# A change to a kernel

A Trainium2 kernel in Tile. Each change is traced through the code before it is run; then its result is given, and at the end why.

## The inputs

From the reference program:

~~~python
D_MODEL = 1024
BATCH = 1
SEQ = 256
DEPTH = 2
N_MIXERS = 4
RMS_EPS = 1e-6
D_FF = ((8 * D_MODEL // 3 + 255) // 256) * 256
DA_HEAD_DIM = 64
DA_HEADS = D_MODEL // (2 * DA_HEAD_DIM)
DA_QBLOCK = 128
RT_HEADS = 4
RT_KEY_DIM = D_MODEL // RT_HEADS
RT_VAL_DIM = 2 * RT_KEY_DIM
RT_CHUNK = 128
SG_WIDTH = 3 * D_MODEL
SG_GROUPS = 8
SG_CHUNK = 128
LRU_WIDTH = ((4 * D_MODEL // 3 + 255) // 256) * 256
LRU_BLOCK = 128
LRU_BLOCKS = LRU_WIDTH // LRU_BLOCK
CONV_WIDTH = 4
RG_C = 8.0
kernel_name = "hybrid_interleaved_macaron_trunk"
~~~

The reference program's inputs, by name, type and shape:

~~~text
x: float32 [1, 256, 1024]
ffn1_norm: float32 [2, 1024]
ffn1_w_in: float32 [2, 1024, 5632]
ffn1_w_out: float32 [2, 2816, 1024]
mix_norm: float32 [2, 1024]
ffn2_norm: float32 [2, 1024]
ffn2_w_in: float32 [2, 1024, 5632]
ffn2_w_out: float32 [2, 2816, 1024]
da_w_in: float32 [1, 1024, 3072]
da_q_gain: float32 [1, 64]
da_k_gain: float32 [1, 64]
da_lambda: float32 [1, 4, 64]
da_subln: float32 [1, 128]
da_w_out: float32 [1, 1024, 1024]
rt_w_in: float32 [1, 1024, 6144]
rt_subln: float32 [1, 4, 512]
rt_w_out: float32 [1, 2048, 1024]
sg_w_in: float32 [0, 1024, 6144]
sg_v_gain: float32 [0, 3072]
sg_w_s: float32 [0, 8, 128, 128]
sg_b_s: float32 [0, 8, 128]
sg_w_out: float32 [0, 3072, 1024]
lr_w_in: float32 [0, 1024, 3072]
lr_conv_w: float32 [0, 4, 1536]
lr_conv_b: float32 [0, 1536]
lr_w_a: float32 [0, 12, 128, 128]
lr_b_a: float32 [0, 1536]
lr_w_x: float32 [0, 12, 128, 128]
lr_b_x: float32 [0, 1536]
lr_lambda: float32 [0, 1536]
lr_w_out: float32 [0, 1536, 1024]
~~~

## The kernel

This version passes the check below.

~~~python
import math
from contextlib import ExitStack
import numpy as np
import concourse.bass as bass
import concourse.tile as tile
from concourse import mybir
from concourse.masks import make_identity
from concourse._compat import with_exitstack
F32 = mybir.dt.float32
F32R = mybir.dt.float32r
BF16 = mybir.dt.bfloat16
AF = mybir.ActivationFunctionType
ALU = mybir.AluOpType
AX = mybir.AxisListType
P = 128
D = 1024
T = 256
NT = T // P
KD = D // P
FF = 2816
EPS = 1e-6
DA_H = 8
DH = 64
RT_H = 4
DV = 512
LAM_INIT = 0.8 - 0.6 * math.exp(0.0)
FAR = 1e30
ROOT_D = 32.0
TAIL = 2
C_DIST = 0
C_DEC = 384
C_END = C_DEC + RT_H * 384
def constants():
    c = np.zeros((P, C_END), np.float32)
    p = np.arange(P)[:, None]
    k = np.arange(T)[None, :]
    for off, n, q0 in ((0, P, 0), (P, T, P)):
        d = (q0 + p) - k[:, :n]
        c[:, C_DIST + off : C_DIST + off + n] = np.where(d >= 0, d, FAR)
    for h in range(RT_H):
        log_g = math.log(1.0 - 2.0 ** (-5.0 - h))
        d = k - p
        dec = np.where(d >= 0, np.exp(np.maximum(d, 0) * log_g), 0.0) / 16.0
        at = C_DEC + h * 384
        c[:, at : at + T] = dec
        c[:, at + T : at + 384] = dec[:, :P]
    return c
class Flow:
    SOON = 300
    def __init__(self):
        self.now, self.tasks, self.n = 0.0, [], 0
        self.urgent, self.idle = 0, lambda: None
        self.free = {"DVE": 0.0, "ACT": 0.0}
    def spawn(self, gen):
        task = {"gen": gen, "due": self.now, "done": False, "n": self.n}
        self.n += 1
        self.tasks.append(task)
        self.step(task)
        return task
    def step(self, task):
        try:
            task["due"] = self.now + next(task["gen"])
        except StopIteration:
            task["done"] = True
            self.tasks.remove(task)
    def tick(self, ns):
        self.now += ns
        while due := [t for t in self.tasks if t["due"] <= self.now]:
            self.step(min(due, key=lambda t: (t["due"], t["n"])))
        if not self.urgent:
            self.idle()
    def wait(self, until):
        while self.now < until:
            self.tick(min(200, until - self.now))
    def join(self, *tasks):
        for task in tasks:
            while not task["done"]:
                self.step(task)
    def charge(self, engine, ns):
        self.free[engine] = max(self.now, self.free[engine]) + ns
    def behind(self, engine, until):
        self.free[engine] = max(self.free[engine], until)
    def soon(self, at, by=0):
        return at <= self.now + self.SOON + by
class Timed:
    def __init__(self, flow, key, engine, fixed, each):
        self.flow, self.key, self.engine, self.fixed, self.each = flow, key, engine, fixed, each
    def __getattr__(self, name):
        issue = getattr(self.engine, name)
        def call(*args, **kw):
            n = max(math.prod(x.shape[1:]) for x in args if hasattr(x, "shape"))
            self.flow.charge(self.key, self.fixed + self.each * n)
            return issue(*args, **kw)
        return call
class Weights:
    RAW, PARTS = 6, 4
    def __init__(self, nc, vec, sca, pool, flow):
        self.nc, self.vec, self.sca, self.pool, self.flow = nc, vec, sca, pool, flow
        self.loads, self.specs = [], []
        self.raws, self.ready, self.parts, self.ends = [], [], [], []
        self.live = self.taken = self.freed = self.lent = 0
        self.landed = 0.0
        self.todo, self.rounded = [], []
        flow.idle = self.paced
    def add(self, src, shape, pieces=1, then=None):
        self.loads.append((src, shape, pieces, then))
        return len(self.loads) - 1
    def part(self, raw, pieces=1, first=None, then=None, frees=None):
        self.specs.append((raw, pieces, first, then, (raw,) if frees is None else frees))
    def cols(self, w, c0, n, k0=0, nk=KD, pieces=1):
        src = w[k0 * P : (k0 + nk) * P, c0 : c0 + n].rearrange("(k p) c -> p k c", p=P)
        self.part(self.add([src], [nk, n], pieces), pieces)
    def pair(self, w, c0, c1, n, k0, nk, pieces=1, then=None):
        src = [
            w[k0 * P : (k0 + nk) * P, c : c + n].rearrange("(k p) c -> p k c", p=P) for c in (c0, c1)
        ]
        return self.add(src, [nk, 2 * n], pieces, then)
    def rows(self, w, k0):
        src = w[k0 * P : (k0 + 2) * P, :].rearrange("(k p) c -> p k c", p=P)
        self.part(self.add([src], [2, w.shape[1]]))
    def seven(self, w, ci, cj, n):
        b22 = self.pair(w, *cj, n, 4, 4)
        b12 = self.pair(w, *cj, n, 0, 4, then=(b22 + 1, b22))
        b11 = self.pair(w, *ci, n, 0, 4)
        b21 = self.pair(w, *ci, n, 4, 4)
        self.part(b11, then=(b11, b12), frees=())
        yield
        self.part(b12, frees=())
        yield
        self.part(b21, frees=())
        yield
        self.part(b11, frees=())
        yield
        self.part(b12, first=(b12, b11, b21, ALU.add), frees=(b12, b21))
        yield
        self.part(b11, first=(b11, b11, b22, ALU.subtract))
        yield
        self.part(b22)
        yield
    def load(self, most=1000):
        while len(self.raws) < min(len(self.loads), most) and self.live < self.RAW - self.lent:
            i = len(self.raws)
            parts, shape, pieces, then = self.loads[i]
            raw = self.pool.tile([P] + shape, F32, tag="raw", name=f"raw{i}", bufs=self.RAW)
            n = shape[0] // pieces
            c = shape[-1] // len(parts)
            for k in range(0, shape[0], n):
                for j, part in enumerate(parts):
                    self.nc.sync.dma_start(
                        raw[:, k : k + n, j * c : (j + 1) * c], part[:, k : k + n, :]
                    )
            self.landed = max(self.landed, self.flow.now + 2000) + 1.5 * math.prod(shape)
            self.raws.append(raw)
            self.ready.append(self.landed)
            self.live += 1
            if then:
                self.dma_sum(*then)
    def dma_sum(self, to, by):
        self.nc.gpsimd.dma_start(self.raws[to], self.raws[by], accum_op=ALU.add)
        self.ready[to] = max(self.ready[to], self.ready[by], self.flow.now) + 9000
    def lend(self, name, dtype, shape):
        self.lent += 1
        return self.pool.tile([P] + shape, dtype, tag="raw", name=name, bufs=self.RAW)
    def give_back(self):
        self.lent -= 1
    def haste(self):
        return 2000 * max(0, 3 - (len(self.parts) - len(self.rounded) - self.taken))
    def can_round(self, forced=False):
        if self.todo:
            return True
        i = len(self.parts)
        if i >= min(len(self.specs), self.freed + self.PARTS):
            return False
        self.load()
        raw, _, first, _, _ = self.specs[i]
        need = [raw] if first is None else [raw, *first[1:3]]
        if max(need) >= len(self.raws):
            return False
        return forced or (
            all(self.flow.soon(self.ready[n]) for n in need)
            and (first is None or self.flow.soon(self.flow.free["DVE"], self.haste()))
        )
    def round(self):
        flow = self.flow
        if not self.todo:
            i = len(self.parts)
            raw, pieces, first, _, _ = self.specs[i]
            if first is not None:
                to, a, b, op = first
                flow.behind("DVE", max(self.ready[a], self.ready[b]))
                self.vec.tensor_tensor(self.raws[to], self.raws[a], self.raws[b], op)
                self.ready[to] = flow.free["DVE"]
            shape = self.loads[raw][1]
            hi = self.pool.tile([P] + shape, F32R, tag="hi", name=f"hi{i}", bufs=self.PARTS)
            lo = self.pool.tile([P] + shape, F32R, tag="lo", name=f"lo{i}", bufs=self.PARTS)
            n = shape[0] // pieces
            self.todo = [(i, slice(k, k + n)) for k in range(0, shape[0], n)]
            self.parts.append((hi, lo))
            self.ends.append(0)
        i, ks = self.todo.pop(0)
        raw = self.specs[i][0]
        flow.behind("ACT", self.ready[raw])
        self.sca.copy(self.parts[i][0][:, ks, :], self.raws[raw][:, ks, :])
        self.rounded.append((i, ks, not self.todo, flow.free["ACT"]))
    def remain(self):
        i, ks, last, end = self.rounded.pop(0)
        hi, lo = self.parts[i]
        raw, _, _, then, frees = self.specs[i]
        self.flow.behind("DVE", end)
        self.vec.tensor_tensor(
            lo[:, ks, :], self.raws[raw][:, ks, :], hi[:, ks, :], ALU.subtract
        )
        if last:
            self.ends[i] = self.flow.free["DVE"]
            if then:
                self.ready[then[0]] = max(self.ready[then[0]], self.ends[i])
                self.dma_sum(*then)
            for raw in frees:
                self.raws[raw] = None
                self.live -= 1
            self.load()
    def paced(self):
        flow = self.flow
        while True:
            by = self.haste()
            if self.rounded and flow.soon(self.rounded[0][3]) and flow.soon(flow.free["DVE"], by):
                self.remain()
            elif len(self.rounded) < 2 and flow.soon(flow.free["ACT"], by) and self.can_round():
                self.round()
            else:
                return
    def take(self):
        i = self.taken
        while len(self.ends) <= i or not self.ends[i]:
            if len(self.parts) > i and not (self.todo and self.todo[0][0] == i):
                self.remain()
            else:
                assert self.can_round(True)
                self.round()
        self.taken += 1
        self.flow.wait(self.ends[i] - 400)
        return self.parts[i]
    def free(self, n=1):
        self.freed += n
def issued(tc):
    return tc.nc.cur_bb.bb.instructions
def keep_order(tc, start, *engines):
    before = {}
    dep = mybir.DependencyInfo(mybir.DependencyClass.NoSync, mybir.DependencyReason.DATA)
    for ins in issued(tc)[start:]:
        if engines and ins.engine not in engines:
            continue
        if ins.engine in before:
            tc.add_manual_dep(ins, before[ins.engine], dep, reason="order")
        before[ins.engine] = ins.name
@with_exitstack
def trunk_kernel(ctx: ExitStack, tc: tile.TileContext, io, out: bass.AP):
    nc = tc.nc
    const = ctx.enter_context(tc.tile_pool(name="const", bufs=1))
    wpool = ctx.enter_context(tc.tile_pool(name="wpool", bufs=4))
    act = ctx.enter_context(tc.tile_pool(name="act", bufs=1))
    blkp = ctx.enter_context(tc.tile_pool(name="blkp", bufs=9))
    work = ctx.enter_context(tc.tile_pool(name="work", bufs=2))
    small = ctx.enter_context(tc.tile_pool(name="small", bufs=4))
    psum = ctx.enter_context(tc.tile_pool(name="psum", bufs=8, space=bass.MemoryType.PSUM))
    flow = Flow()
    vec = Timed(flow, "DVE", nc.vector, 160, 1.04)
    sca = Timed(flow, "ACT", nc.scalar, 190, 0.85)
    wts = Weights(nc, vec, sca, wpool, flow)
    def bank(name):
        return psum.tile([P, 512], F32, tag="ps", name=name)
    def blk(name, dtype, shape):
        return blkp.tile([P] + shape, dtype, tag="blk", name=name)
    h = [act.tile([P, D], F32, tag=f"h{t}", name=f"h{t}") for t in range(NT)]
    def load_x(t):
        for n in range(2):
            ns = slice(n * 512, (n + 1) * 512)
            nc.sync.dma_start(h[t][:, ns], io["x"][0, t * P : (t + 1) * P, ns])
    g_row = blk("g_row", F32, [D])[0:1, :]
    nc.sync.dma_start(g_row, io["ffn1_norm"][0:1, :])
    load_x(0)
    ident = const.tile([P, P], F32, name="ident")
    make_identity(nc, ident)
    half = const.tile([P, 8], F32, name="half")
    vec.memset(half, -0.5)
    ones = const.tile([1, P], F32, name="ones")
    vec.memset(ones, 1.0)
    PAIRS = {"a": (2, 3), "b": (5, 6), "c": (8, 9)}
    ITEMS = (
        "u0 u1 a a o0 a a o1 a u4 a o2 a b b o3 b b o4 b u7 b o5 b c c o6 c c o7 c c u10 c o8"
    ).split()
    def plan_ffn(w_in, w_out):
        first = not wts.specs
        cols = lambda j: (j * 256, FF + j * 256)
        pairs = {p: wts.seven(w_in, cols(i), cols(j), 256) for p, (i, j) in PAIRS.items()}
        for item in ITEMS:
            if item in pairs:
                next(pairs[item])
                continue
            j = int(item[1:])
            if item[0] == "u":
                for i in range(2):
                    pieces = (4, 2)[i] if first and j == 0 else 1
                    wts.part(wts.pair(w_in, *cols(j), 256, 4 * i, 4, pieces), pieces)
            else:
                wts.rows(w_out, 2 * j)
        for c in range(FF // 256 - TAIL, FF // 256):
            wts.rows(w_out, 2 * c)
    def plan_tokens(w, c0):
        for i in range(2):
            wts.cols(w, c0, 512, 4 * i, 4)
    plan_ffn(io["ffn1_w_in"][0], io["ffn1_w_out"][0])
    w = io["da_w_in"][0]
    for c0 in (0, D, 512, D + 512, 2 * D, 2 * D + 512):
        plan_tokens(w, c0)
    for c in range(KD // 2):
        wts.rows(io["da_w_out"][0], 2 * c)
    plan_ffn(io["ffn2_w_in"][0], io["ffn2_w_out"][0])
    plan_ffn(io["ffn1_w_in"][1], io["ffn1_w_out"][1])
    w = io["rt_w_in"][0]
    for hd in range(RT_H):
        plan_tokens(w, 2 * D + hd * DV)
        wts.cols(w, hd * 256, 256)
        wts.cols(w, D + hd * 256, 256)
        plan_tokens(w, 2 * D + RT_H * DV + hd * DV)
    for c in range(RT_H * DV // 256):
        wts.rows(io["rt_w_out"][0], 2 * c)
    plan_ffn(io["ffn2_w_in"][1], io["ffn2_w_out"][1])
    def mm(ps, lhsT, rhs, start, stop, more=False):
        nc.tensor.matmul(ps, lhsT=lhsT, rhs=rhs, start=start, stop=stop, skip_group_check=more)
        flow.tick(7 + rhs.free_size() / 2.4 if lhsT.dtype == F32R else 7 + rhs.free_size() / 0.6)
    xn = [None]
    def mm_tokens(ps, t, part, k0, nk, first, last):
        hi, lo = part
        for k in range(nk):
            xh = xn[0][:, k0 + k, t * P : (t + 1) * P]
            xl = xn[0][:, k0 + k, T + t * P : T + (t + 1) * P]
            mm(ps, xh, hi[:, k, :], first and k == 0, False)
            mm(ps, xl, hi[:, k, :], False, False)
            mm(ps, xh, lo[:, k, :], False, last and k == nk - 1)
    def mm_product(ps, left, part, more=False):
        hi, lo = part
        for k in range(KD // 2):
            lh, ll = left(k)
            mm(ps, lh, hi[:, k, :], k == 0 and not more, False, more)
            mm(ps, ll, hi[:, k, :], False, False, more)
            mm(ps, lh, lo[:, k, :], False, k == KD // 2 - 1, more)
        wts.free()
    def mm_cols(ps, part, c):
        hi, lo = part
        cs = slice(c * P, (c + 1) * P)
        for k in range(KD):
            both = [
                (ps, hi[:, k, cs], xn[0][:, k, :], k == 0, k == KD - 1),
                (ps[:, :T], lo[:, k, cs], xn[0][:, k, :T], False, False),
            ]
            for args in reversed(both) if k == KD - 1 else both:
                mm(*args)
    def transposes(name, src, n):
        pt = bank(name)
        for j in range(n):
            nc.tensor.transpose(pt[:, j * P : (j + 1) * P], src[:, j * P : (j + 1) * P], ident)
        flow.now += 115 * n
        return pt
    def proj_tokens(each, before=(None, None)):
        ws = [wts.take() for _ in range(2)]
        for t in range(NT):
            if before[t] is not None:
                flow.join(before[t])
            ps = bank(f"pj{flow.n}_{t}")
            for i, part in enumerate(ws):
                mm_tokens(ps, t, part, 4 * i, 4, i == 0, i == 1)
                if t == NT - 1:
                    wts.free()
            each(t, ps)
    def split_to(hi, lo, src):
        sca.copy(hi, src)
        flow.behind("DVE", flow.free["ACT"])
        vec.tensor_tensor(lo, src, hi, ALU.subtract)
    def sum_halves(out_ap, ps, name):
        rest = work.tile([P, T], F32, tag="hh", name=f"rest_{name}", bufs=4)
        sca.copy(rest, ps[:, T:])
        flow.behind("DVE", flow.free["ACT"])
        vec.tensor_tensor(out_ap, ps[:, :T], rest, ALU.add)
    def load_gain(src, scale=1.0, n=D, tag="gain"):
        g = work.tile([P, n], F32, tag=tag, name=f"g{flow.n}_{src.tensor.name}", bufs=1)
        nc.sync.dma_start(g, src.partition_broadcast(P))
        if scale != 1.0:
            vec.tensor_scalar_mul(g, g, scale)
        return g
    ssp = {}
    def square_half(t, n, name):
        if n == 0:
            ssp[t] = small.tile([P, 2], F32, tag=f"ssp{t}", name=f"ssp_{name}{t}", bufs=2)
        junk = work.tile([P, 512], BF16, tag="junk", name=f"junk_{name}{t}{n}", bufs=1)
        sca.activation(
            junk,
            h[t][:, n * 512 : (n + 1) * 512],
            AF.Square,
            scale=1.0 / ROOT_D,
            accum_out=ssp[t][:, n : n + 1],
        )
    def inv_rms(ss_ap, n, name):
        r = small.tile([P, n], F32, tag=f"r{n}", name=f"r_{name}")
        nc.gpsimd.tensor_tensor(r, ss_ap, half[:, :n], ALU.pow)
        return r
    def new_xn(name):
        return act.tile([P, KD, 2 * T], F32R, tag="xn", name=f"xn_{name}")
    xs = {}
    def norm_transpose(t, dst, gain, name, sums=None):
        v = small.tile([P, 1], F32, tag="ssv", name=f"v_{name}{t}")
        vec.tensor_scalar(v, ssp[t][:, 0:1], ssp[t][:, 1:2], EPS, ALU.add, ALU.add)
        r = inv_rms(v, 1, f"{name}{t}")
        x = xs[t] = blk(f"xs_{name}{t}", F32, [2, 512])
        for n in range(2):
            sl = slice(n * 512, (n + 1) * 512)
            vec.scalar_tensor_tensor(x[:, n, :], h[t][:, sl], r, gain[n], ALU.mult, ALU.mult)
        yield 3200
        for n in range(2):
            pt = transposes(f"pt_{name}{t}{n}", x[:, n, :], 4)
            split_to(
                dst[:, n * 4 : n * 4 + 4, t * P : (t + 1) * P],
                dst[:, n * 4 : n * 4 + 4, T + t * P : T + (t + 1) * P],
                pt.rearrange("p (k c) -> p k c", c=P),
            )
            if n == 0:
                yield 600
        if t == NT - 1:
            flow.urgent -= 1
            if sums is not None:
                sums.append(flow.spawn(sums_transpose(sums, name)))
    def sums_transpose(sums, name):
        x0, x1 = xs[0], xs[1]
        yield 500
        ab = blk(f"ab_{name}", F32, [2, 512])
        cd = blk(f"cd_{name}", F32, [2, 512])
        vec.tensor_tensor(ab[:, 0, :], x1[:, 1, :], x1[:, 0, :], ALU.subtract)
        vec.scalar_tensor_tensor(
            ab[:, 1, :], ab[:, 0, :], -1.0, x0[:, 0, :], ALU.mult, ALU.subtract
        )
        vec.tensor_tensor(cd[:, 0, :], x0[:, 0, :], x1[:, 0, :], ALU.subtract)
        vec.scalar_tensor_tensor(
            cd[:, 1, :], x0[:, 1, :], -1.0, ab[:, 1, :], ALU.mult, ALU.subtract
        )
        for i, src in ((2, cd), (1, ab), (0, ab), (3, cd)):
            yield max(1000, flow.free["DVE"] - flow.now + 500)
            pt = transposes(f"ps_{name}{i}", src[:, i % 2, :], 4)
            s = blk(f"sum_{name}{i}", F32R, [2, 4, P])
            split_to(s[:, 0], s[:, 1], pt.rearrange("p (k c) -> p k c", c=P))
            sums[i] = s
    class OutProj:
        def __init__(self, nk, src, coef, name, gain, last=False, sums=None):
            self.nk, self.src, self.coef, self.name = nk, src, coef, name
            self.gain, self.last, self.sums = gain, last, sums
            self.ys = None
        def mms(self, t, c0, n, c, part):
            hi, lo = part
            y = self.ys[t, c0 // 512][:, c0 % 512 : c0 % 512 + n]
            for k in range(2):
                kk = 2 * c + k
                ah, al = self.src(kk)
                ah, al = ah[:, t * P : (t + 1) * P], al[:, t * P : (t + 1) * P]
                cs = slice(c0, c0 + n)
                more = self.last and (t, c0 // 512) == (NT - 1, 1)
                mm(y, ah, hi[:, k, cs], kk == 0, False, more)
                mm(y, al, hi[:, k, cs], False, False, more)
                mm(y, ah, lo[:, k, cs], False, kk == self.nk - 1, more)
        def chunk(self, c):
            if self.ys is None:
                self.ys = {
                    (t, i): bank(f"y_{self.name}{t}{i}") for t in range(NT) for i in range(2)
                }
            part = wts.take()
            for t in range(NT):
                for i in range(2):
                    self.mms(t, i * 512, 512, c, part)
            wts.free()
        def finish(self):
            name, last = self.name, self.last
            pieces = [[(0, 512), (512, 512)] for _ in range(NT)]
            if last:
                pieces[-1][1:] = [(512, 256), (768, 256)]
            tails = [wts.take() for _ in range(TAIL)]
            tasks = []
            if not last:
                xn[0] = new_xn(name)
            for t in range(NT):
                for c0, n in pieces[t]:
                    if not last and (t, c0) == (0, 512):
                        flow.urgent += 1
                    for i, part in enumerate(tails):
                        self.mms(t, c0, n, self.nk // 2 - TAIL + i, part)
                        if t == NT - 1 and c0 + n == D:
                            wts.free()
                    cs = slice(c0, c0 + n)
                    y = self.ys[t, c0 // 512][:, c0 % 512 : c0 % 512 + n]
                    vec.scalar_tensor_tensor(
                        h[t][:, cs], y, self.coef, h[t][:, cs], ALU.mult, ALU.add
                    )
                    if last:
                        nc.sync.dma_start(out[0, t * P : (t + 1) * P, cs], h[t][:, cs])
                    else:
                        square_half(t, c0 // 512, name)
                if not last:
                    halves = [self.gain[:, :512], self.gain[:, 512:]]
                    tasks.append(
                        flow.spawn(norm_transpose(t, xn[0], halves, name, self.sums))
                    )
            return tasks
    def out_proj(nk, src, coef, name, gain, sums=None):
        y = OutProj(nk, src, coef, name, gain, sums=sums)
        for c in range(nk // 2 - TAIL):
            y.chunk(c)
        return y.finish()
    def new_sums():
        return [None] * 4
    def ffn(name, before, sums, next_gain, next_sums=None, last=False):
        hT, done, ends = {}, {}, {}
        def gate(tag, src, sign=1.0):
            s = work.tile([P, 256], F32, tag="s", name=f"s_{tag}")
            sca.activation(s, src[:, :256], AF.Silu, scale=sign)
            flow.behind("DVE", flow.free["ACT"])
            g = work.tile([P, 256], F32, tag="hh", name=f"g_{tag}", bufs=4)
            if sign == 1.0:
                vec.tensor_tensor(g, src[:, 256:], s, ALU.mult)
            else:
                vec.scalar_tensor_tensor(g, src[:, 256:], sign, s, ALU.mult, ALU.mult)
            return g, flow.free["DVE"]
        def finish_unit(j, gs):
            yield max(g[1] for g in gs) - flow.now + 500
            pt = bank(f"ptg_{name}{j}")
            for i in range(2):
                for t in range(NT):
                    at = (2 * i + t) * P
                    nc.tensor.transpose(
                        pt[:, at : at + P], gs[t][0][:, i * P : (i + 1) * P], ident
                    )
            flow.now += 300
            hT[j] = blk(f"hT_{name}{j}", F32R, [2, 2, T])
            split_to(hT[j][:, :, 0, :], hT[j][:, :, 1, :], pt.rearrange("p (i c) -> p i c", c=T))
            ends[j] = flow.free["DVE"]
        def unit(j):
            ws, gs = [], []
            for t in range(NT):
                if j == 0:
                    flow.join(before[t])
                if t == 0:
                    ws = [wts.take() for _ in range(2)]
                ps = bank(f"ps_{name}{j}{t}")
                for i, part in enumerate(ws):
                    mm_tokens(ps, t, part, 4 * i, 4, i == 0, i == 1)
                    if t == NT - 1:
                        wts.free()
                gs.append(gate(f"{name}{j}{t}", ps))
                if name == "f0" and j == t == 0:
                    keep_order(tc, opening)
            done[j] = flow.spawn(finish_unit(j, gs))
        def units(i, j):
            yield
            flow.join(sums[-1])
            tag = f"{name}{i}"
            def x(t, k0):
                ts, tl = slice(t * P, (t + 1) * P), slice(T + t * P, T + (t + 1) * P)
                return lambda k: (xn[0][:, k0 + k, ts], xn[0][:, k0 + k, tl])
            def s(n):
                return lambda k: (sums[n][:, 0, k, :], sums[n][:, 1, k, :])
            def out_of(what, ps):
                to = work.tile([P, 512], F32, tag="xs", name=f"{what}_{tag}", bufs=3)
                sca.copy(to, ps)
                return to, flow.free["ACT"]
            b1 = bank(f"b1_{tag}")
            mm_product(b1, x(0, 0), wts.take())
            p1, copied = out_of("p1", b1)
            yield
            b3 = bank(f"b3_{tag}")
            mm_product(b3, s(2), wts.take())
            p7, seven = out_of("p7", b3)
            yield
            b2 = bank(f"b2_{tag}")
            mm_product(b2, x(0, 4), wts.take())
            flow.behind("DVE", copied)
            vec.tensor_tensor(p1, b2, p1, ALU.add)
            g11 = gate(f"{tag}_11", p1)
            yield
            flow.wait(copied)
            mm_product(b1, s(1), wts.take(), True)
            u2, copied = out_of("u2", b1)
            yield
            flow.wait(seven)
            mm_product(b3, x(1, 4), wts.take(), True)
            flow.behind("DVE", copied)
            vec.tensor_tensor(u2, b3, u2, ALU.add)
            g21 = gate(f"{tag}_21", u2)
            done[i] = flow.spawn(finish_unit(i, (g11, g21)))
            yield
            flow.wait(copied)
            mm_product(b1, s(0), wts.take(), True)
            vec.scalar_tensor_tensor(p7, b1, -1.0, p7, ALU.mult, ALU.subtract)
            summed = flow.free["DVE"]
            g22 = gate(f"{tag}_22", p7)
            yield
            flow.wait(summed)
            mm_product(b1, s(3), wts.take(), True)
            g12 = gate(f"{tag}_12", b1, -1.0)
            done[j] = flow.spawn(finish_unit(j, (g12, g22)))
            yield
        def src(k):
            flow.join(done[k // 2])
            flow.wait(ends[k // 2])
            return hT[k // 2][:, k % 2, 0, :], hT[k // 2][:, k % 2, 1, :]
        y = OutProj(FF // P, src, 0.5, f"{name}o", next_gain, last, next_sums)
        pairs = {p: units(*ij) for p, ij in PAIRS.items()}
        for p in pairs.values():
            next(p)
        for item in ITEMS:
            if item in pairs:
                next(pairs[item])
            else:
                {"u": unit, "o": y.chunk}[item[0]](int(item[1:]))
        return y.finish()
    def attention(before, next_gain, next_sums):
        dist = const.tile([P, 384], F32, name="dist")
        nc.sync.dma_start(dist, io["consts"][:, C_DIST : C_DIST + 384])
        gq = const.tile([P, 1], F32, name="gq")
        gk = const.tile([P, 1], F32, name="gk")
        go = const.tile([P, 1], F32, name="go")
        for m in range(2):
            ms = slice(m * DH, (m + 1) * DH)
            nc.sync.dma_start(gq[ms, :], io["da_q_gain"].rearrange("a d -> d a"))
            nc.sync.dma_start(gk[ms, :], io["da_k_gain"].rearrange("a d -> d a"))
        nc.sync.dma_start(go, io["da_subln"].rearrange("a d -> d a"))
        vec.tensor_scalar_mul(gk, gk, math.sqrt(DH))
        vec.tensor_scalar_mul(go, go, math.sqrt(2 * DH) * (1.0 - LAM_INIT))
        lam = work.tile([P, 4, DH], F32, tag="a", name="lam")
        nc.sync.dma_start(lam, io["da_lambda"][0].partition_broadcast(P))
        lp = const.tile([P, 2, DH], F32, name="lp")
        vec.tensor_tensor(lp, lam[:, 0::2, :], lam[:, 1::2, :], ALU.mult)
        ls = const.tile([P, 2], F32, name="ls")
        vec.tensor_reduce(ls, lp, AX.X, ALU.add)
        le = const.tile([P, 2], F32, name="le")
        sca.activation(le, ls, AF.Exp)
        nlam = const.tile([P, 1], F32, name="nlam")
        vec.tensor_scalar(nlam, le[:, 1:2], le[:, 0:1], LAM_INIT, ALU.subtract, ALU.subtract)
        def grouped_norm(ps, ng, dim, name, w0, w1):
            sq = work.tile([P, 512], F32, tag="xs", name=f"sq_{name}", bufs=3)
            sca.activation(sq, ps, AF.Square)
            ss = small.tile([P, ng], F32, tag=f"ss{ng}", name=f"ss_{name}")
            vec.tensor_reduce(ss, sq.rearrange("p (g d) -> p g d", d=dim), AX.X, ALU.add)
            vec.tensor_scalar_add(ss, ss, dim * EPS)
            r = inv_rms(ss, ng, name)
            yield w0
            qn = work.tile([P, 512], F32, tag="xs", name=f"qn_{name}", bufs=3)
            vec.tensor_tensor(
                qn.rearrange("p (g d) -> p g d", d=dim),
                ps.rearrange("p (g d) -> p g d", d=dim),
                r.unsqueeze(2).broadcast_to([P, ng, dim]),
                ALU.mult,
            )
            yield w1
            return transposes(f"ptn_{name}", qn, 4).rearrange("p (j c) -> p j c", c=P)
        def heads_norm(t, ps, dst, gcol, name):
            pt = yield from grouped_norm(ps, 8, DH, name, 4000, 7000)
            sca.activation(dst[:, :, t * P : (t + 1) * P], pt, AF.Identity, scale=gcol)
        def proj_heads(gcol, name, before=(None, None)):
            dst = blk(f"T_{name}", F32, [4, T])
            tasks = []
            proj_tokens(
                lambda t, ps: tasks.append(
                    flow.spawn(heads_norm(t, ps, dst, gcol, f"{name}{t}"))
                ),
                before,
            )
            return dst, tasks
        sides = (slice(0, P), slice(P, 384))
        def head(g, hh, qT, kT, need, wait, res):
            yield wait
            flow.join(*need)
            slope = 2.0 ** (-8.0 * (g * 4 + hh + 1) / DA_H)
            z = small.tile([P, 4], F32, tag="z", name=f"z_{g}{hh}")
            ps_ = []
            for m in range(2):
                name = f"{g}{hh}{m}"
                ms = slice(m * DH, (m + 1) * DH)
                ps = bank(f"s_{name}")
                nc.tensor.matmul(
                    ps[:, 0:P], lhsT=qT[ms, hh, 0:P], rhs=kT[ms, hh, 0:P], start=True, stop=True
                )
                nc.tensor.matmul(
                    ps[:, P:384], lhsT=qT[ms, hh, P:T], rhs=kT[ms, hh, :], start=True, stop=True
                )
                flow.now += 650
                sb = work.tile([P, 384], F32, tag="a", name=f"sb_{name}")
                vec.scalar_tensor_tensor(sb, dist, -slope, ps[:, :384], ALU.mult, ALU.add)
                nm = small.tile([P, 2], F32, tag="nm", name=f"nm_{name}")
                p = work.tile([P, 384], F32, tag="sb"[m], name=f"p_{name}")
                for t, cs in enumerate(sides):
                    vec.tensor_reduce(nm[:, t : t + 1], sb[:, cs], AX.X, ALU.max, negate=True)
                    sca.activation(
                        p[:, cs],
                        sb[:, cs],
                        AF.Exp,
                        bias=nm[:, t : t + 1],
                        accum_out=z[:, 2 * m + t : 2 * m + t + 1],
                    )
                ps_.append(p)
            yield (2500, 5000)[g]
            rz = small.tile([P, 4], F32, tag="rz", name=f"rz_{g}{hh}")
            vec.reciprocal(rz, z)
            vec.tensor_scalar(rz[:, 2:4], rz[:, 2:4], nlam, None, ALU.mult)
            a = work.tile([P, 384], F32, tag="att", name=f"att_{g}{hh}")
            for t, cs in enumerate(sides):
                vec.tensor_scalar(
                    ps_[1][:, cs], ps_[1][:, cs], rz[:, 2 + t : 3 + t], None, ALU.mult
                )
                vec.scalar_tensor_tensor(
                    a[:, cs], ps_[0][:, cs], rz[:, t : t + 1], ps_[1][:, cs], ALU.mult, ALU.add
                )
            yield (6500, 5500)[g]
            pt = transposes(f"pa_{g}{hh}", a, 3)
            if hh % 2 == 0:
                res[g, hh // 2] = blk(f"aT_{g}{hh}", F32, [2, 384])
            sca.copy(res[g, hh // 2][:, hh % 2, :], pt[:, :384])
        aTs, oT = {}, {}
        def values(g, v, need, outs):
            po = [bank(f"po_{g}{t}") for t in range(NT)]
            for hh in range(4):
                flow.join(need[hh])
                if hh == 0:
                    yield (800, 5000)[g]
                aT = aTs[g, hh // 2][:, hh % 2, :]
                hs = slice(hh * P, (hh + 1) * P)
                for t, cs, vt, first, last in (
                    (0, slice(0, P), 0, True, True),
                    (1, slice(P, T), 0, True, False),
                    (1, slice(T, 384), 1, False, True),
                ):
                    nc.tensor.matmul(
                        po[t][:, hs], lhsT=aT[:, cs], rhs=v[:, vt, hs], start=first, stop=last
                    )
                flow.now += 670
                yield 0
            norms = [flow.spawn(values_norm(g, t, po[t], outs)) for t in range(NT)]
            yield 0
            flow.join(*norms)
        def values_norm(g, t, po, outs):
            wait = (2500, (3500, 4500)[t])[g]
            pt = yield from grouped_norm(po, 4, 2 * DH, f"o{g}{t}", 3500, wait)
            hi = outs[:, :, 0, t * P : (t + 1) * P]
            lo = outs[:, :, 1, t * P : (t + 1) * P]
            sca.activation(hi, pt, AF.Identity, scale=go)
            flow.behind("DVE", flow.free["ACT"])
            vec.scalar_tensor_tensor(lo, pt, go, hi, ALU.mult, ALU.subtract)
        heads = {}
        for g in range(2):
            qT, tq = proj_heads(gq, f"q{g}", before if g == 0 else (None, None))
            kT, tk = proj_heads(gk, f"k{g}")
            waits = [(11000, 12000)[g] + 4000 * hh for hh in range(4)]
            heads[g] = [
                flow.spawn(head(g, hh, qT, kT, tq + tk, wait, aTs)) for hh, wait in enumerate(waits)
            ]
        tv = []
        for g in range(2):
            v = blk(f"v_{g}", F32, [NT, 512])
            proj_tokens(lambda t, ps, v=v: sca.copy(v[:, t, :], ps))
            oT[g] = wts.lend(f"oT_{g}", F32R, [4, 2, T])
            tv.append(flow.spawn(values(g, v, heads[g], oT[g])))
        def src(k):
            flow.join(tv[k // 4])
            if k == 4 and wts.lent == 2:
                wts.give_back()
            return oT[k // 4][:, k % 4, 0, :], oT[k // 4][:, k % 4, 1, :]
        ready = out_proj(KD, src, 1.0, "dao", next_gain, next_sums)
        wts.give_back()
        return ready
    def retention(before, next_gain, next_sums):
        mT, done = [], []
        def mix(hd, v, qk, sg, sub, dec, pair):
            yield 4000
            sT = bank(f"sT_{hd}")
            for cs, ks, qs in (
                (slice(0, T), slice(0, P), slice(0, T)),
                (slice(T, 384), slice(P, T), slice(P, T)),
            ):
                for dk in range(2):
                    nc.tensor.matmul(
                        sT[:, cs],
                        lhsT=qk[:, 2 + dk, ks],
                        rhs=qk[:, dk, qs],
                        start=dk == 0,
                        stop=dk == 1,
                    )
            flow.now += 1300
            pT = work.tile([P, 384], F32, tag="att", name=f"pT_{hd}")
            vec.tensor_tensor(pT, sT[:, :384], dec, ALU.mult)
            ph = work.tile([P, 384], F32R, tag="s", name=f"ph_{hd}")
            pl = work.tile([P, 384], F32R, tag="b", name=f"pl_{hd}")
            split_to(ph, pl, pT)
            yield 3500
            po = [bank(f"rpo_{hd}{t}") for t in range(NT)]
            for t, cs, vt, first, last in (
                (0, slice(0, P), 0, True, True),
                (1, slice(P, T), 0, True, False),
                (1, slice(T, 384), 1, False, True),
            ):
                for lhs, rhs in ((ph, 0), (ph, 1), (pl, 0)):
                    nc.tensor.matmul(
                        po[t],
                        lhsT=lhs[:, cs],
                        rhs=v[rhs][:, vt, :],
                        start=first and lhs is ph and rhs == 0,
                        stop=last and lhs is pl,
                    )
            flow.now += 2000
            rs = []
            for t in range(NT):
                junk = work.tile([P, 512], BF16, tag="junk", name=f"rj_{hd}{t}", bufs=1)
                ss = small.tile([P, 1], F32, tag="ssr", name=f"ssr_{hd}{t}")
                sca.activation(junk, po[t], AF.Square, accum_out=ss)
                vec.tensor_scalar_add(ss, ss, DV * EPS)
                rs.append(inv_rms(ss, 1, f"rt{hd}{t}"))
            yield from gated(hd, po, rs, sg, pair)
        def gated(hd, po, rs, sg, pair):
            while len(gates[hd]) < NT:
                yield 1000
            ms = []
            for t in range(NT):
                m = work.tile([P, 512], F32, tag="xs", name=f"m_{hd}{t}", bufs=3)
                vec.scalar_tensor_tensor(m, po[t], rs[t], sg[:, t, :], ALU.mult, ALU.mult)
                ms.append(m)
            yield 4500
            for t in range(NT):
                pt = transposes(f"ptm_{hd}{t}", ms[t], 4).rearrange("p (j c) -> p j c", c=P)
                split_to(
                    pair[:, :, 0, t * P : (t + 1) * P], pair[:, :, 1, t * P : (t + 1) * P], pt
                )
                yield 0
        gates = {}
        for hd in range(RT_H):
            dec = work.tile([P, 384], F32, tag="dec", name=f"dec_{hd}", bufs=1)
            nc.sync.dma_start(dec, io["consts"][:, C_DEC + hd * 384 : C_DEC + (hd + 1) * 384])
            sub = load_gain(io["rt_subln"][0, hd], math.sqrt(DV), DV, "sub")
            v = [blk(f"rv_{hd}{i}", F32R, [NT, DV]) for i in range(2)]
            proj_tokens(
                lambda t, ps: split_to(v[0][:, t, :], v[1][:, t, :], ps),
                before if hd == 0 else (None, None),
            )
            qk = blk(f"rqk_{hd}", F32, [4, T])
            for i in range(2):
                part = wts.take()
                for c in range(2):
                    ps = bank(f"pqk_{hd}{i}{c}")
                    mm_cols(ps, part, c)
                    if c == 1:
                        wts.free()
                    sum_halves(qk[:, 2 * i + c, :], ps, f"qk{hd}{i}{c}")
            sg = blk(f"sg_{hd}", F32, [NT, DV])
            pair = wts.lend(f"mT_{hd}", F32R, [4, 2, T])
            mT.append(pair)
            gates[hd] = []
            done.append(flow.spawn(mix(hd, v, qk, sg, sub, dec, pair)))
            def gate(t, ps):
                sca.activation(sg[:, t, :], ps, AF.Silu)
                vec.tensor_tensor(sg[:, t, :], sg[:, t, :], sub, ALU.mult)
                gates[hd].append(t)
            proj_tokens(gate)
        def src(k):
            flow.join(done[k // 4])
            if RT_H - wts.lent < k // 4:
                wts.give_back()
            return mT[k // 4][:, k % 4, 0, :], mT[k // 4][:, k % 4, 1, :]
        ready = out_proj(RT_H * DV // P, src, 1.0, "rto", next_gain, next_sums)
        wts.give_back()
        return ready
    wts.load(1)
    load_x(1)
    wts.load()
    warm = bank("warm")
    for _ in range(3):
        nc.tensor.transpose(warm[:, :P], ident, ident)
    g0 = [bank(f"g0{n}") for n in range(2)]
    for n in range(2):
        nc.tensor.matmul(
            g0[n], lhsT=ones, rhs=g_row[:, n * 512 : (n + 1) * 512], start=True, stop=True
        )
    for _ in range(3):
        nc.tensor.transpose(warm[:, :P], ident, ident)
    xn[0] = new_xn("in")
    flow.urgent += 1
    ready = []
    opening = len(issued(tc))
    for n in range(2):
        square_half(0, n, "in")
    sums = new_sums()
    ready.append(flow.spawn(norm_transpose(0, xn[0], g0, "in")))
    for _ in range(4):
        wts.round()
    for _ in range(2):
        wts.remain()
    flow.join(ready[0])
    for _ in range(2):
        wts.remain()
    for n in range(2):
        square_half(1, n, "in")
    for _ in range(4):
        wts.round()
    wts.remain()
    ready.append(flow.spawn(norm_transpose(1, xn[0], g0, "in", sums)))
    for _ in range(3):
        wts.remain()
    ready = ffn("f0", ready, sums, load_gain(io["mix_norm"][0]))
    sums = new_sums()
    ready = attention(ready, load_gain(io["ffn2_norm"][0]), sums)
    then = new_sums()
    ready = ffn("f1", ready, sums, load_gain(io["ffn1_norm"][1]), then)
    ready = ffn("f2", ready, then, load_gain(io["mix_norm"][1]))
    sums = new_sums()
    ready = retention(ready, load_gain(io["ffn2_norm"][1]), sums)
    ffn("f3", ready, sums, None, last=True)
    keep_order(tc, 0, mybir.EngineType.SP)
    assert wts.freed == len(wts.specs) and not flow.tasks
_INS = [
    "x", "ffn1_norm", "ffn1_w_in", "ffn1_w_out", "mix_norm", "ffn2_norm", "ffn2_w_in", "ffn2_w_out",
    "da_w_in", "da_q_gain", "da_k_gain", "da_lambda", "da_subln", "da_w_out",
    "rt_w_in", "rt_subln", "rt_w_out",
]
def kernel(**inputs):
    import concourse.bacc as _bacc
    from concourse.bass_utils import run_bass_kernel_spmd as _run
    nc = _bacc.Bacc("TRN2", target_bir_lowering=False, num_devices=1)
    arrays, io = {}, {}
    given = {n: np.ascontiguousarray(inputs[n]) for n in _INS} | {"consts": constants()}
    for name, a in given.items():
        arrays[f"in_{name}_dram"] = a
        io[name] = nc.dram_tensor(
            f"in_{name}_dram", a.shape, mybir.dt.from_np(a.dtype), kind="ExternalInput"
        ).ap()
    out = nc.dram_tensor("out_0_dram", (1, T, D), F32, kind="ExternalOutput").ap()
    with tile.TileContext(nc) as tc:
        trunk_kernel(tc, io, out)
    r = _run(nc, [arrays], core_ids=[0])
    return r.results[0]["out_0_dram"]
~~~

## The check

Each version is built for the chip and then run in the instruction-level simulator with its race detector on. The run must end, and the outputs must be finite and agree with the reference within bounds. A version can fail by a data race, a semaphore race, a deadlock, NaN or inf, wrong values, a read of memory that it has not written, or a refusal by the build. The simulator fills memory that was never written with NaN and refuses most reads of bytes that still belong to an earlier tile. Tile gives a tile its slot at its first write; tiles of one tag take their slots in the order in which the code first writes them, while other ready work may be reordered; a deadlock over slots is found when the kernel is built.

## Change 1, to the kernel above

~~~diff
--- before.py
+++ after.py
@@ -916,7 +916,7 @@
     sums = new_sums()
     ready = retention(ready, load_gain(io["ffn2_norm"][1]), sums)
     ffn("f3", ready, sums, None, last=True)
-    keep_order(tc, 0, mybir.EngineType.SP)
+    keep_order(tc, 0, mybir.EngineType.SP, mybir.EngineType.DVE)
     assert wts.freed == len(wts.specs) and not flow.tasks
 _INS = [
     "x", "ffn1_norm", "ffn1_w_in", "ffn1_w_out", "mix_norm", "ffn2_norm", "ffn2_w_in", "ffn2_w_out",
~~~

### Trace

1. The one hunk adds `mybir.EngineType.DVE` to the final `keep_order(tc, 0, ...)`. It adds NoSync edges between consecutive DVE instructions of `issued(tc)[0:]`. No tile, shape, bank, tag, operand or instruction changes.

2. What the edges are. `before` is keyed by `ins.engine`, so each DVE instruction gets `tc.add_manual_dep(ins, before[ins.engine], dep, reason="order")` to the previous DVE instruction. The first gets none. Every edge points back in trace order, as the data edges do, so no cycle forms from data edges alone. Nothing is removed, so the set of allowed orders only shrinks. Values and writers stay as they were, and races, NaN, wrong values and unwritten reads have no new source.

3. Is the call legal for DVE? `keep_order(tc, opening)` in `unit` already chains all engines from `opening` to f0's first gate, so those DVE pairs now get a second edge. The body of `add_manual_dep` is not printed.

4. The remaining question is slots. A tile takes its slot at its first write and frees it after its last access. Suppose the first write W of a tile needs a slot whose holder is last accessed by R, traced after W. The passing code survives this if R can be pulled ahead. With SP and DVE both chained, it deadlocks if R depends on a DVE instruction at or after one that depends on W. So each tag is counted in trace order.

5. `hi`/`lo`, bufs 4. `can_round` stops at `self.freed + self.PARTS`, and `wts.free()` follows the part's last matmul in `mm_product`, `proj_tokens`, `chunk` and `finish`. Part i is written only after part i−4's reads are traced.

6. `raw`, bufs 6. `load` needs `self.live < self.RAW - self.lent`, and `live` drops after the last `remain`. `lend` raises `lent` without checking `live`, so six raws may be live when `oT_0` is lent. Its first write is in `values_norm`, after the 3500 and 2500 yields, unless `flow.join(tv[0])` forces it. The ACT write `sca.activation(hi, pt, ...)` and then DVE's `lo` need a slot. If no raw has been freed by then, the freeing `remain` is a later DVE instruction. In between, `proj_tokens` for `v_1` frees two parts and `paced` drains two raws, so live ≤ 4 = 6 − 2 before either write. Retention consumes 6 parts per head against one lend, so its lends get the same relief.

7. `xs`, bufs 3, in `units`. The order is p1, p7, u2. p1 dies at `g11` and u2 at `g21`; p7 dies at `g22`. The next pair's p1 takes the oldest freed slot. In attention, `sq` dies at its `tensor_reduce`, while `qn` lives 7000 until its transposes. Tasks are spaced about 5300 apart (24 matmuls × 220): qn(q0) spans 4000–11000 and qn(q1) 9300–16300, and sq(k0) falls at 10600. The peak is 3.

8. `hh`, bufs 4. g11 and g21 die in `finish_unit(i)`, due `max(g[1]) - flow.now + 500` later. g22 and g12 make 4. An interleaved `u4` adds two g while an earlier pair may be pending, for example `a u4 a`: g11, g21, then two more make 4. The readers of g are PE transposes, with due times a few µs away against items of 2600–10000, so they are traced before a fifth g.

9. `att`, bufs 2. `a` is written after the second yield and read 6500 (g=0) or 5500 later, with heads 4000 apart, so two are live. Tags `s` and `b` hold `p` from head start to +2500 or +5000. For g=1 that is two live. FFN's `s` dies at once in `gate`. Group 0 heads start 11000–23000 after spawn. Group 1 spawns about 21000 later and starts 12000 after that, so the groups do not overlap.

10. PSUM, 8 banks, and `blk`, 9 slots. In FFN there are four `ys`, b1, b3, b2 or a unit's ps, and `ptg`, which reaches 8. In `a u4`, four ys, b1, ps0, ps1 and ptg would make 8, and ps0 dies at its `gate`, traced before ps1. `small` tags (`r8`, `z`, `nm`, bufs 4) hold at most two or three. These counts rest on `Flow`'s simulated clock, estimated here and not run exactly.

11. Weighing. The change only narrows ordering, and every tag counted fits its slots in trace order. The riskiest new constraint is DVE's `lo` write into a lent `raw` slot, closed by `self.live < self.RAW - self.lent` with the frees in step 6. A build-time slot deadlock from a timing miscount is the remaining possibility. The forecast is a pass.

Verdict before the run: it passes the check (chance of passing: 72 in 100).

### Result

The version deadlocked.

~~~text
DeadlockException: Deadlock detected!
Tile hi56_2386 (needed by I-2388, InstTensorCopy from kernel.py::93) is waiting for a slot of tag 'hi' of pool 'wpool' (bufs=4); all of that tag's slots are held by hi52_2043, hi53_2073, hi54_2135, hi55_2262.
Tile oT_0_2160 (needed by I-2243, InstActivation from kernel.py::93) is waiting for a slot of tag 'raw' of pool 'wpool' (bufs=6); all of that tag's slots are held by raw46_1764, raw47_1821, raw48_1910, raw49_2081, raw50_2117, raw51_2147.
If the tiles on a line above must be live at the same time, raise bufs= for their tag or give some of them another tag.
  line 938, in kernel: with tile.TileContext(nc) as tc:
~~~

## Trying a fix

The activation I-2243 is the first write of `oT_0`; `raw46` to `raw51` hold all six raw slots. `lend` raises `lent` but does not lower `live`. `raw46` feeds part 55, whose `hi55_2262` was made after I-2243, so its freeing subtraction in `remain` is traced after `values_norm`'s DVE write of `lo`. The added DVE edge puts that subtraction behind `lo`, `lo` needs the activation, and the activation needs `raw46`'s slot. Step 6 relied on frees by `v_1`, but `proj_tokens` frees parts only at `t == NT - 1`. The copy I-2388 wanting `hi56` while `hi52` to `hi55` hold their slots is likely a consequence. A repair that keeps the DVE edges can retire enough raws before a lent tile's first write. Doing it there, when more parts are freed than at `lend`, also covers `oT_1` and retention's `mT` tiles.

~~~diff
--- before.py
+++ after.py
@@ -162,4 +162,11 @@
         self.lent += 1
         return self.pool.tile([P] + shape, dtype, tag="raw", name=name, bufs=self.RAW)
+    def reserve(self):
+        while self.live > self.RAW - self.lent:
+            if self.rounded:
+                self.remain()
+            else:
+                assert self.can_round(True)
+                self.round()
     def give_back(self):
         self.lent -= 1
@@ -748,4 +755,5 @@
             hi = outs[:, :, 0, t * P : (t + 1) * P]
             lo = outs[:, :, 1, t * P : (t + 1) * P]
+            wts.reserve()
             sca.activation(hi, pt, AF.Identity, scale=go)
             flow.behind("DVE", flow.free["ACT"])
@@ -830,4 +838,5 @@
             yield 4500
             for t in range(NT):
+                wts.reserve()
                 pt = transposes(f"ptm_{hd}{t}", ms[t], 4).rearrange("p (j c) -> p j c", c=P)
                 split_to(
~~~

Before `oT_0` is written, 52 parts are freed, so part 55 may be rounded and `raw46` retired: five live raws plus one lent tile fit six slots. `oT_1` and the `mT` tiles find similar room, because their neighbouring parts each free one raw. The DVE edges stay. Forced rounding shifts the simulated clock slightly, and the new assertion could fire if too few parts are freed. A second slot deadlock in another tag that this one hid is the larger risk. Chance of passing: 77 in 100.

The patched version passed the check.

The run confirms that `reserve` removes the deadlock with the DVE edges kept; it cures the fault. Its hunks at `values_norm` and `gated` were not tested apart, and nothing ran on a chip. The patch gives up some freedom: forced rounding goes ahead of lent writes. The cause's "when more parts are freed than at `lend`" is false for `oT_0`: the count is 52 at both places.

## Why change 1 failed

A first write waits until a holder of the slot is released, as the message shows, and `keep_order` forbids a chained engine from pulling that release ahead, as the code shows. Before the change DVE was unchained past f0's first gate, so the scheduler could run the subtraction in `remain` ahead of the `lo` write and free a slot.

On a chip. The build stops while the instructions are being ordered, so no program exists and nothing reaches a chip.

The trace in hindsight. Step 6 found the hazard and then closed it falsely. It put the first write of `oT_0` "after the 3500 and 2500 yields, unless `flow.join(tv[0])` forces it". It missed `flow.join(*norms)` in `values`, whose loop calls `self.step(task)` whatever the task's `due`. Those two yields therefore give `paced` no tick, and the write can come while tile 0 of `v_1` is still being traced.

The claim that "`proj_tokens` for `v_1` frees two parts" before the write is therefore false, and so is "live ≤ 4". The only relief was the part that `freed + PARTS` = 56 already allowed. `paced` rounds only when its tests on `Flow`'s clock pass, and it had not yet done so. `reserve` forces that work in the patched version.

Step 11 cited `self.live < self.RAW - self.lent` as the closing line. That test only stops new loads and frees nothing already loaded. Its statement that "every tag counted fits its slots in trace order" is false for `raw`: six raws and `oT_0` make seven claims on six slots.

To carry over. When a change chains an engine in trace order, take each tile whose tag may have no free slot when it is first written. Place its first write exactly, following any join that skips yields, and check that no access the slot's release waits for is, or depends on, a chained instruction traced after one that is, or depends on, that write.
